# A change to a kernel

A Trainium2 kernel in raw Bass. Each change is traced through the code before it is run; then its result is given, and at the end why.

## The inputs

From the reference program:

~~~python
D_MODEL = 1024
BATCH = 1
SEQ = 256
DEPTH = 2
CTX_LEN = 256
GRID_W = 64
HEAD_DIM = 64
A_Q_HEADS = 6
A_KV_HEADS = 2
F_GROUPS = 4
F_GROUP_CH = 64
C_Q_HEADS = 6
C_KV_HEADS = 2
WINDOW = 128
Q_BLOCK = 128
ROPE_THETA = 10000.0
AXIS_ROT = HEAD_DIM // 2
D_FF = -(-8 * D_MODEL // (3 * 256)) * 256
NORM_EPS = 1e-6
NEG_INF = -1e30
Q_A_W = A_Q_HEADS * HEAD_DIM
KV_A_W = A_KV_HEADS * HEAD_DIM
F_W = F_GROUPS * F_GROUP_CH
Q_C_W = C_Q_HEADS * HEAD_DIM
KV_C_W = C_KV_HEADS * HEAD_DIM
IN_WIDTH = Q_A_W + 2 * KV_A_W + F_W + Q_C_W + 2 * KV_C_W
MIX_WIDTH = Q_A_W + F_W + Q_C_W
RMS_EPS = 1e-6
N_BRANCH = 3
A_HEADS = 6
A_WIDTH = A_HEADS * HEAD_DIM
A_BLOCK = 256
A_TOPK = 3
A_QCHUNK = 32
B_HEADS = 6
B_WIDTH = B_HEADS * HEAD_DIM
B_KV_DIM = HEAD_DIM
B_TOPK = 256
B_IDX_HEADS = 4
B_IDX_DIM = HEAD_DIM
B_QCHUNK = 128
C_GROUPS = ((128, 1), (512, 4), (2048, 16))
C_SLOTS = 4
C_HEADS = C_SLOTS * len(C_GROUPS)
C_WIDTH = C_SLOTS * HEAD_DIM
C_BLOCK = 128
def setup_inputs(seed=0):
    out = dict(first_inputs(seed))
    for name, value in second_inputs(seed + 1).items():
        if name != "x":
            out[name + "_2"] = value
    return out
def setup_inputs(seed=0):
    import zlib
    import numpy as np
    out = dict(_drawn_inputs(seed))
    spreads = {}
    factors = {'b_ada': 2.869,
     'g_mix': 3.531,
     'q_norm': 8.0,
     'k_norm': 8.0,
     'sink': 8.0,
     'norm_g_2': 3.952,
     'final_norm_g_2': 2.824}
    for name, (base, spread) in spreads.items():
        noise = np.random.default_rng([zlib.crc32(name.encode()), seed]).standard_normal(out[name].shape)
        drawn = base * np.exp(spread * noise) if base else spread * noise
        out[name] = jnp.asarray(drawn.astype(out[name].dtype))
    for name, factor in factors.items():
        out[name] = (out[name] * factor).astype(out[name].dtype)
    return out
~~~

## The kernel

This version passes the check below. Parts that the changes do not touch are left out, as marked.

~~~python
from contextlib import ExitStack
import numpy as np
import concourse.bass as bass
from concourse import mybir
ALU = mybir.AluOpType
ACT = mybir.ActivationFunctionType
AX = mybir.AxisListType
F32 = mybir.dt.float32
F32R = mybir.dt.float32r
P = 128
D = 1024
KC = D // P
HD = 64
SEQ = 256
NT = SEQ // P
# ... lines 16 to 46 left out
    dict(pieces=[(0, 512)], kind="qk", norm=False, chunk=0),
    dict(pieces=[(512, 768), (1536, 1792)], kind="qk", norm=False, chunk=4),
    dict(pieces=[(2756, 3268)], kind="qk", norm=False, chunk=13),
    dict(pieces=[(3268, 3780)], kind="qk", norm=False, chunk=17),
    dict(pieces=[(3780, 4292)], kind="qk", norm=False, chunk=21),
    dict(pieces=[(4292, 4676)], kind="v", off=452),
    dict(pieces=[(4676, 5060)], kind="v", off=836),
]
INDEX_AT = {3: (0, 0), 4: (0, 2), 5: (1, 0), 6: (1, 2)}
SV_A, SV_B, SV_IW, SV_C = 0, 384, 448, 452
GATE_UNITS = [[(1152, 1408)], [(1408, 1536), (2048, 2176)], [(2176, 2432)], [(5060, 5316)]]
MERGE_GATE = 5316
TURN_LAG = (3, 2)
HALF_GATES = [(1, 1) if i in (8, 9, 10, 11, 12) else (0, 1) if i == 18 else (1, 0) for i in range(19)]
GATES_BY = [sum(map(sum, HALF_GATES[0:i + 1])) // 2 for i in range(19)]
MERGE_BRANCHES = (0, 2, 1)
ADA_HEAD = [(0, b) for b in (0, 2, 1, 3)]
FIRST_UNITS = (2, 9)
ADA_BESIDE = [[(0, b) for b in range(4, 12)] + [(1, b) for b in range(4)],
              [(1, b) for b in range(4, 12)]]
def width(pieces):
    return sum(b - a for a, b in pieces)
def proj_jobs(blocks, tiles, kv_tiles=()):
    out = []
    for b, blk in enumerate(blocks):
        w = width(blk["pieces"])
        for t in list(tiles) + list(kv_tiles):
# ... lines 74 to 86 stand in the diff
        sbuf_top = [SBUF_BASE]
        def sb(name, shape, dt=F32):
            size = 4 * int(np.prod(shape[1:]))
            t = nc.alloc_sbuf_tensor_at(name, shape, dt, offset=sbuf_top[0])
            where[name] = sbuf_top[0]
            sbuf_top[0] += -(-size // 32) * 32
            return t
        def within(name, of, at, shape, dt=F32):
            return nc.alloc_sbuf_tensor_at(name, shape, dt, offset=where[of] + at)
        def sem(name):
            return ctx.enter_context(nc.semaphore(name))
        where = {}
        resid = sb("resid", [P, 2 * NT, D])
        scr = sb("scr", [P, 2 * NT, D])
        hTh = sb("hTh", [P, KC, 4 * P], F32R)
        hTl = sb("hTl", [P, KC, 4 * P], F32R)
        raw = sb("raw", [P, RING, UNIT])
        wh = sb("wh", [P, SPLIT, UNIT], F32R)
        wl = sb("wl", [P, SPLIT, UNIT], F32R)
        vals = sb("vals", [P, 2440])
        qkT = sb("qkT", [P, 25 * SEQ])
        work = sb("work", [P, 5376])
        ident = sb("ident", [P, P])
        identr = sb("identr", [P, P], F32R)
        sel = sb("sel", [P, 2 + 2 * P])
        rope1 = sb("rope1", [P, NT, 128])
# ... lines 113 to 147 left out
        ffh = within("ffh", "work", 0, [P, 2, 2, 512], F32R)
        ffl = within("ffl", "work", 8192, [P, 2, 2, 512], F32R)
        wmaskr = within("wmaskr", "wmask", 0, [P, NT, SEQ], F32R)
        masks2r = within("masks2r", "gates", 0, [P, 4, NT, SEQ], F32R)
        adar0 = within("adar0", "work", 8192, [P, 2, 512])
        crows = within("crows", "work", 16384, [16, P])
        grows = within("grows", "work", 16896, [56, P])
        silg = within("silg", "work", 16384, [P, 2, 512])
# ... lines 156 to 158 left out
        isc = work[:, 0:512].rearrange("p (t n) -> p t n", t=2)
        itmp = work[:, 512:768]
        hval = work[:, 0:1536].rearrange("p (s n) -> p s n", s=3)
        diag = qkT[:, 16 * SEQ:18 * SEQ].rearrange("p (t n) -> p t n", n=P)
        wtmp = work[:, 1536:2048]
        branch = work[:, 0:3072].rearrange("p (s g n) -> p s g n", s=2, g=3)
# ... lines 165 to 170 left out
        masks2 = gates[:, 0, :, :].rearrange("p b (m t n) -> p (b m) t n", m=2, t=NT)
# ... lines 172 to 180 left out
        def parts(n, w):
            return [x[:, n % SPLIT, 0:(UNIT // w) * w].rearrange("p (k w) -> p k w", w=w) for x in (wh, wl)]
        def norm_banks(step, l, stream):
            if step == "norm2":
                return (5, 6, 7, 3) if l else (4, 5, 3, 2)
            if stream == 1:
                return (5, 6, 7, 3) if step == "norm1" else (5, 6, 7, 4)
            if step == "norm1" and l == 1:
                return (4, 5, 6, 7)
            return (5, 6, 7, 2) if step == "norm1b" and l == 0 else (5, 6, 7, 3)
        def row_order(step, l):
            found = []
            for a_, b_ in [X, C] if step == "norm1" or (step == "norm1b" and l == 0) else [X]:
                if (step, l) == ("norm2", 1):
                    found.append([(a_, 0), (b_, 0), (a_, 1), (b_, 1)])
                elif step == "norm1b" or (step, l) == ("final", 1):
                    found.append([(a_, 0), (b_, 0), (a_, 1), (a_, None), (b_, 1), (b_, None)])
                elif (step, l) == ("norm1", 1):
                    found.append([(a_, 0), (a_, 1), (b_, 0), (a_, None), (b_, 1), (b_, None)])
                else:
                    found.append([(a_, 0), (a_, 1), (b_, 0), (b_, 1), (a_, None), (b_, None)])
            return found
        def ada_rows(la, b, n):
            return (adar0 if (la, b) in ADA_HEAD else adar)[:, n % 2, :]
        AGAIN, AGAIN_BANKS = {2: (0, 1, 2), 3: (3,)}, (7, 3, 4, 7)
        def gain(l, k):
# ... lines 207 to 224 stand in the diff
        gains_loaded = sem("gains_loaded")
        masks_loaded = sem("masks_loaded")
        unit_loaded = [sem(f"unit_loaded{i}") for i in range(RING)]
        out_stored = sem("out_stored")
        gates_free = sem("gates_free")
        setup_dve = sem("setup_dve")
        setup_pool = sem("setup_pool")
        setup_pe = sem("setup_pe")
        cols_ready = sem("cols_ready")
        csil_ready = sem("csil_ready")
        ada_half = sem("ada_half")
        bias_zeroed = sem("bias_zeroed")
        bias_loaded = sem("bias_loaded")
        ada_row = sem("ada_row")
        ada_spread_done = sem("ada_spread_done")
        ada_kept = sem("ada_kept")
        early_loaded = sem("early_loaded")
        lists_loaded = sem("lists_loaded")
        rows_loaded = [sem(f"rows_loaded{s}") for s in range(2)]
        mod_ready = sem("mod_ready")
        rstd_ready = sem("rstd_ready")
        xn_ready = sem("xn_ready")
        diag_ready = sem("diag_ready")
        hval_ready = sem("hval_ready")
        xnT_done = sem("xnT_done")
        hT_ready = sem("hT_ready")
# ... lines 251 to 284 left out
        masks_rounded = sem("masks_rounded")
# ... lines 286 to 307 left out
        program = [("ada", 0), ("norm1", 0), ("proj1", 0), ("att1", 0), ("wout1", 0), ("norm1b", 0), ("ffn", 0),
                   ("norm1", 1), ("proj1", 1), ("att1", 1), ("wout1", 1), ("norm1b", 1), ("ffn", 1)]
# ... lines 310 to 312 left out
        def tiles_of(l):
            return X + C if l == 0 else X
        def jobs1(l):
            return proj_jobs(FIRST_BLOCKS, tiles_of(l), () if l == 0 else C)
# ... lines 317 to 344 left out
        def pairs_second():
            found, last = [], []
            for kind in "AB":
                for j in range(3):
                    for t in X:
                        nk = (t + 1) * P
                        mask = (t * P, nk, masks2r[:, 0, t, t * P:nk]) if kind == "A" else (0, nk, wmaskr[:, t, 0:nk])
# ... lines 352 to 357 left out
            for j in range(2):
                for t in X:
                    nk = (t + 1) * P
                    at = [[SV_C + HD * (4 * g + 2 * j + x) for g in range(3)] for x in range(2)]
                    found.append(dict(
                        q=[[T2(13 + 2 * g + j, HD * x, t * P, nk) for x in range(2)] for g in range(3)],
                        k=[[T2(19 + 2 * g + j, HD * x, 0, nk) for x in range(2)] for g in range(3)],
                        masks=[(0, nk, masks2r[:, 1 + g, t, 0:nk]) for g in range(3)], nk=nk, sink=None,
# ... lines 366 to 370 left out
        for step, l in program:
            if step not in ("att1", "att2"):
                continue
            steps = pairs_first(l) if step == "att1" else pairs_second()
            for i, u in enumerate(steps):
                u["w"] = len(u["q"]) * u["nk"]
                u["turns"] = -(-2 * u["w"] // 512)
                u["step"], u["turn0"], u["pair"] = att_at["step"], att_at["turn"], att_at["pair"]
                att_at["step"] += 1
                att_at["turn"] += u["turns"]
                att_at["exp"] += 2 if u["sink"] is None else 3
# ... lines 382 to 387 left out
                else:
# ... lines 389 to 391 left out
                    if step == "att2" and steps[i - 1 - u["n"]]["kind"] == "M":
                        at = 2304 + 256 * u["n"]
                held = scr[:, 0, :] if step == "att1" and i % 4 == 3 else work[:, at:at + 1024 + 512 * (u["kind"] == "M")]
                u["score"] = held[:, 0:2 * u["w"]]
                u["probT"] = work[:, at_t:at_t + 2 * u["w"]].rearrange("p (c q) -> p c q", q=P)
# ... lines 397 to 401 left out
            att[step, l] = steps
        def pairs_until(step, l):
            return att[step, l][-1]["pair"] + 1
        def mixT(chunk, lo, hi, second):
            at = SEQ if second else 0
# ... lines 407 to 440 left out
        for step, l in program:
            if step in ("ada", "att1"):
                for n, (la, b) in enumerate(ADA_HEAD if step == "ada" else ADA_BESIDE[l]):
# ... lines 444 to 446 left out
                    if step == "ada" and n in (0, 3):
                        pieces = FIRST_BLOCKS[0]["pieces"]
                        done = (half_used, 1) if n == 0 else (group_done, len(tiles_of(l)))
                        plan(wide_loads(a["w_in"][l], pieces, len(units), n // 3), done[0],
                             plan_count.next(*done), 4 * width(pieces))
# ... lines 452 to 458 left out
            if step in ("wout1", "wout2"):
                tiles = tiles_of(l) if step == "wout1" else X
# ... lines 461 to 485 left out
            if step == "ffn":
                nt = len(tiles_of(l))
# ... lines 488 to 505 left out
        def _(sp):
# ... lines 507 to 568 left out
            while u < len(units):
                if u == ffn_first[1][0] + 35:
                    sp.wait_ge(gates_free, 1)
                    sp.dma_start(gates[:, 0, :, :], consts["masks2"]).then_inc(masks_loaded, 16)
# ... lines 573 to 582 left out
        def _(pe):
# ... lines 584 to 602 left out
            def ada_sums(la, b, at=None):
                n = ada_n[0]
                at = n % 2 if at is None else at
# ... lines 606 to 635 left out
            def turn_sums(l):
                row0[0], xn0[0] = c.now(hT_ready), c.now(xn_ready)
                c.next(hT_ready, 8)
                c.next(xn_ready, 4)
                for n in range(2):
# ... lines 641 to 644 left out
                    for kk, b in enumerate(norm_banks("norm2", l, 0)):
                        o = bank(b) if n == 0 else ps[b]
                        for x in range(2):
                            k = 2 * kk + x
                            mm = pe.transpose(o[:, SEQ * x + P * n:SEQ * x + P * n + P],
                                              resid[:, n, P * k:P * k + P], ident[:, :])
                        if n == 1:
                            mm.then_inc(xnT_done, 1)
                            freed[b] = (hT_ready, row0[0] + kk + 1)
            def turn_normed(pairs):
                pe.wait_ge(xn_ready, xn0[0] + 4)
                for kk in pairs:
                    b = AGAIN_BANKS[kk]
                    o = bank(b)
                    for x in range(4):
                        k, n = 2 * kk + x // 2, x % 2
                        mm = pe.transpose(o[:, P * x:P * x + P], xn2[:, n, P * k:P * k + P], ident[:, :])
                    mm.then_inc(xnT_done, 1)
                    freed[b] = (hT_ready, row0[0] + 4 + kk + 1)
# ... lines 664 to 697 left out
            row0, xn0, diag0 = [0], [0], [0]
            def turn_rows(step, l, s, pairs=range(KC // 2), tiles=(0, 1), by_tile=True):
                order = [(n, kk) for n in tiles for kk in pairs]
                if not by_tile:
                    order = [(n, kk) for kk in pairs for n in tiles]
                for n, kk in order:
                    pe.wait_ge(diag_ready, diag0[0] + 2 * s + n + 1)
                    b = norm_banks(step, l, s)[kk]
                    o = bank(b) if n == 0 else ps[b]
                    for x in range(2):
                        k = 2 * kk + x
# ... lines 709 to 711 left out
                    if n == 1:
                        mm.then_inc(xnT_done, 1)
                        freed[b] = (hT_ready, row0[0] + rows_place(step, l, s, kk))
            def norm(streams, step, l):
                row0[0], diag0[0] = c.now(hT_ready), c.now(diag_ready)
                c.next(hT_ready, 4 * streams)
                c.next(diag_ready, 2 * streams)
            def narrow(u, k0, k1, rhs, free, at=None, halves=(0, 1)):
                b = WIDE[pj[0] % 5] if at is None else at
                pj[0] += at is None
# ... lines 722 to 728 left out
                if halves[-1] == 1:
                    mm.then_inc(group_done, 1)
                    freed[b] = (free, c.next(free))
            def wide(us, groups, w, free, between=None, ring=WIDE, order=None, in_front={}, fresh=None):
                banks, arrived = [], 0
                for hf, n in order or [(hf, n) for hf in range(2) for n in range(len(groups))]:
# ... lines 735 to 752 left out
                    if hf == 1:
                        mm.then_inc(group_done, 1)
                        freed[banks[n]] = (free, c.next(free))
# ... lines 756 to 759 left out
            def rows_at(step, l, s, k):
                pe.wait_ge(hT_ready, row0[0] + rows_place(step, l, s, k // 2))
            def turn(n_chunks, source, free=tp_evac):
# ... lines 763 to 768 left out
                freed[b] = (free, c.next(free))
            def proj(blocks, jobs, ring, fresh):
# ... lines 771 to 779 left out
                def turn_roped(leave=0):
                    while len(ready) > leave:
                        v, slot, lo, chunks = ready.pop(0)
                        pe.wait_ge(roped_ready, v)
                        for c0 in range(0, chunks, 4):
                            turn(min(4, chunks - c0), lambda n: roped[:, slot, lo + P * (c0 + n):lo + P * (c0 + n) + P])
                def between_halves(b):
                    if blocks is SECOND_BLOCKS:
# ... lines 788 to 790 left out
                    if blocks is SECOND_BLOCKS and b in AGAIN:
                        turn_normed(AGAIN[b])
                    if blocks is SECOND_BLOCKS and b - 1 in INDEX_AT:
                        index_scores(*INDEX_AT[b - 1])
                def turns_in_front(b):
                    if blocks is SECOND_BLOCKS:
# ... lines 797 to 800 left out
                at = SEQ if blocks is SECOND_BLOCKS else 0
# ... lines 802 to 819 left out
            def attention(steps, second, beside, vals_ready):
                lag = TURN_LAG[second]
                def logits(u):
# ... lines 823 to 826 left out
                    for g, mask in enumerate(u["masks"]):
# ... lines 828 to 830 left out
                        if mask is not None:
# ... lines 832 to 838 left out
                def turn_probs(u):
                    pe.wait_ge(prob_ready, 2 * u["step"] + 2)
                    for n in range(u["turns"]):
# ... lines 842 to 849 left out
                def values(u):
# ... lines 851 to 861 left out
                    if u["n"] == 1:
                        freed[at] = (gated, u["gate1"]) if second else (mix_split, u["pair"] + 1)
                for i in range(len(steps) + lag + 1):
                    if i < len(steps):
                        if steps[i]["kind"] == "B" and steps[i - 1]["kind"] != "B":
                            pe.wait_ge(picks_done, c.next(picks_done, 2))
                        logits(steps[i])
                    if 0 <= i - lag < len(steps):
                        turn_probs(steps[i - lag])
                    next(beside, None)
                    if i == lag + 1:
                        pe.wait_ge(evac_act, vals_ready)
                    if 0 <= i - lag - 1 < len(steps):
                        values(steps[i - lag - 1])
# ... lines 876 to 917 left out
            def ffn(l):
                tiles = tiles_of(l)
# ... lines 920 to 937 left out
                def first_gate_up():
                    for s in range(nt // 2):
                        for kind in range(2):
                            have_parts(f0 + kind)
                            hi, lo = parts(split_of[f0 + kind], 256)
                            for f in range(2):
                                at = slice(SEQ * s, SEQ * s + SEQ)
                                if s == 0 and 2 * kind + f not in norm_banks("norm1b", l, 0):
                                    bank(2 * kind + f)
                                for k in range(KC):
                                    if kind == 0 and f == 0:
                                        rows_at("norm1b", l, s, k)
# ... lines 950 to 954 left out
                                if nt == 4 and (s, kind, f) == (0, 1, 0):
                                    turn_rows("norm1b", l, 1, by_tile=False)
# ... lines 957 to 1013 left out
            for step, l in program:
                if step == "ada":
                    start_up()
                if step in ("norm1", "norm1b") and (step, l) != ("norm1", 0):
                    if (step, l) != ("norm1b", 0):
                        norm({"norm1": 2, "norm1b": 1}[step], step, l)
                        turn_rows(step, l, 0, by_tile=step == "norm1b")
# ... lines 1021 to 1028 left out
                if step == "att1":
                    if l == 0:
                        pe.wait_ge(consts_loaded, 16 * N_LATER)
                        pe.wait_ge(masks_rounded, 1)
                    pe.wait_ge(tp_evac, c.now(tp_evac))
                    attention(att[step, l], False, paced(beside_first(l), *beside_slots(l)), c.now(evac_act))
                if step == "gates2":
                    ready2[0] = c.now(evac_act)
                    pj[0] = 0
                    pe.wait_ge(hT_ready, row0[0] + 8)
                    for _ in GATE_UNITS:
                        gate_groups()
                if step == "att2":
                    if l == 0:
                        pe.wait_ge(masks_rounded, 2)
                    pe.wait_ge(tp_evac, c.now(tp_evac))
                    attention(att[step, l], True, merge_gates(), ready2[0])
                if step == "wout1":
# ... lines 1047 to 1052 left out
                    if l == 0:
                        norm(2, "norm1b", 0)
                        in_last = {(1, 3, 2): lambda: turn_rows("norm1b", 0, 0, by_tile=False)}
                    wout(tiles_of(l), lambda n, t: mixT(n, P * t, P * t + P, False), in_first={(1, 0): last_mixed},
# ... lines 1057 to 1072 left out
        def _(act):
# ... lines 1074 to 1080 left out
            def norm_rows(s, step, l):
                for t, hf in row_order(step, l)[s]:
                    if hf is not None:
# ... lines 1084 to 1089 left out
            n_split, n_used, passed = [0], [0], [1]
            def split_ahead(ahead=SPLIT):
                while n_split[0] < min(n_used[0] + ahead, barriers[passed[0]]):
                    w = n_split[0]
                    u, m, _, _ = splits[w]
                    act.wait_ge(*loaded(u))
                    if w >= SPLIT:
                        act.wait_ge(*splits[w - SPLIT][2:])
                    act.activation(wh[:, w % SPLIT, 0:m], raw[:, u % RING, 0:m], ACT.Copy).then_inc(hi_ready, 1)
                    n_split[0] += 1
# ... lines 1100 to 1176 left out
            def attention(steps, splits_at, second, four_at=()):
# ... lines 1178 to 1184 left out
                def probs(i):
                    u, s = steps[i], i % 4
                    act.wait_ge(shift_ready, u["step"] + 1)
                    if i >= u["score_after"]:
                        act.wait_ge(turned, steps[i - u["score_after"]]["turn1"])
                    for x in range(2):
                        act.activation(u["score"][:, x * u["w"]:x * u["w"] + u["w"]], u["logits"][:, x, :], ACT.Exp,
                                       bias=shift[:, s, x:x + 1], scale=SCALE, accum_out=total[:, s, x:x + 1])\
                            .then_inc(exp_done, 1)
                    if u["sink"] is not None:
                        act.activation(sunk[:, s, :], sunk[:, s, :], ACT.Exp).then_inc(exp_done, 1)
                def keep_turned(j):
                    u = steps[j]
                    if j >= 2:
                        act.wait_ge(pv_done, u["step"] - 1)
                    flat = u["probT"].rearrange("p c q -> p (c q)")
                    for n in range(u["turns"]):
                        m = min(512, 2 * u["w"] - 512 * n)
                        act.wait_ge(turned, u["turn0"] + n + 1)
                        act.activation(flat[:, 512 * n:512 * n + m], ps[TURN[(u["turn0"] + n) % 2]][:, 0:m], ACT.Copy)\
                            .then_inc(probT_ready, 1)
                def lead(j):
                    u = steps[j]
                    if u["n"] == 0:
                        return
                    hi, _ = mixT(u["chunk"], u["tok"], u["tok"] + SEQ, second)
                    if second:
                        act.wait_ge(gated, u["gate1"])
                        act.activation(hi, mixv[:, u["pair"] % 2, :], ACT.Copy).then_inc(mix_lead, 1)
                    else:
                        act.wait_ge(pv_done, u["step"] + 1)
# ... lines 1216 to 1227 stand in the diff
                        keep_gate()
                    if 2 * i in four_at:
                        four_half(four_at.index(2 * i))
                    if 0 <= i - behind < len(steps):
                        lead(i - behind)
                    if 2 * i + 1 in four_at:
# ... lines 1234 to 1240 stand in the diff
                act.activation(four[:, 0, :], ps[BESIDE], ACT.Copy).then_inc(four_evac, 1)
            def four_half(n):
                if n % 2:
                    four_led(n // 2)
                else:
                    four_evacuated()
            def four_led(n):
                t0, cc = n // 2 * 2, n % 2
                act.wait_ge(four_done, c.next(four_done))
                act.activation(hTh[:, 3 + cc, P * t0:P * t0 + SEQ], ps[BESIDE][:, 0:SEQ], ACT.Copy).then_inc(four_lead, 1)
            def norm(streams, which, l, step):
                done, row0 = c.now(xnT_done), c.now(hT_ready)
                c.next(xnT_done, 4 * streams)
                c.next(hT_ready, 4 * streams)
                def lead_rows(s, pairs):
                    for kk in pairs:
                        act.wait_ge(xnT_done, done + 4 * s + kk + 1)
                        o = ps[norm_banks(step, l, s)[kk]]
                        for x in range(2):
                            k = 2 * kk + x
                            h, i = hTh[:, k, SEQ * s:SEQ * s + SEQ], o[:, SEQ * x:SEQ * x + SEQ]
                            act.activation(h, i, ACT.Identity, bias=mod[:, l, 3 * which, k, s:s + 1],
                                           scale=scl[:, l, which, k, s:s + 1]).then_inc(hTh_ready, 1)
# ... lines 1264 to 1272 stand in the diff
                if (step, l) == ("norm1", 0):
                    norm_rows(0, step, l)
                    split_ahead(1)
                    act.wait_ge(mod_ready, 1)
                    lead_rows(0, (0, 1))
                    norm_rows(1, step, l)
                    lead_rows(1, (0, 1))
                    split_ahead(2)
                    act.wait_ge(mod_ready, 2)
                    lead_rows(0, (2, 3))
                    lead_rows(1, (2, 3))
                    return
                for s in range(streams):
                    split_ahead(1 + s)
                    norm_rows(s, step, l)
                    split_ahead(1 + s)
                    if s == 0:
                        act.wait_ge(mod_ready, 2 * l + which + 2)
                    lead_rows(s, (0, 1))
                    if step == "norm1" and s == 0:
                        split_ahead(2)
                    lead_rows(s, (2, 3))
                split_ahead()
            turned0 = [0]
            def lead_pairs(pairs, banks, at, scale):
                for kk in pairs:
                    act.wait_ge(xnT_done, turned0[0] + kk + 1)
                    for x in range(2):
                        k = 2 * kk + x
                        act.activation(hTh[:, k, at:at + SEQ], ps[banks[kk]][:, SEQ * x:SEQ * x + SEQ], ACT.Copy,
# ... lines 1303 to 1305 left out
            def norm2(l):
# ... lines 1307 to 1315 left out
                c.next(hT_ready, 8)
# ... lines 1317 to 1339 left out
            def ffn(l):
                nt = len(tiles_of(l))
                f0, g0, _ = ffn_first[l]
                a0 = c.now(actv_ready)
                def lead(u, j):
# ... lines 1345 to 1348 left out
                    act.wait_ge(s, v + (8 if s is gu_done else 4 * nt) * j)
# ... lines 1350 to 1371 left out
            for step, l in program:
                if step == "norm1":
                    norm(2, 0, l, step)
                if step == "norm1b":
                    norm(len(tiles_of(l)) // 2, 1, l, step)
# ... lines 1377 to 1384 left out
                if step == "att1":
                    attention(att[step, l], splits_beside(step, l), False,
                              [slot_of(ada_slots(l) + n, *beside_slots(l)) for n in range(2 * n_four(l))])
                if step in ("wout1", "wout2"):
                    tiles = tiles_of(l) if step == "wout1" else X
# ... lines 1390 to 1418 left out
                if step == "ffn":
                    ffn(l)
                    for t in tiles_of(l):
                        rows_from[t] = [(resid_ready, c.next(resid_ready)) for _ in range(2)]
        @block.vector
        def _(dve):
# ... lines 1425 to 1429 left out
            def own(ins, s):
                ins.then_inc(s, 1)
                dve.wait_ge(s, c.next(s))
            n_split, n_used, passed = [0], [0], [1]
            def split_ahead(ahead=SPLIT):
                while n_split[0] < min(n_used[0] + ahead, barriers[passed[0]]):
                    rest(splits[n_split[0]][0], 0)
                    n_split[0] += 1
# ... lines 1438 to 1444 left out
            own(dve.tensor_copy(cols[:, 0:16], ps[2][:, 0:16]), cols_ready)
            ada_n, spread_at = [0], []
            def ada_take(la, b, at=None):
# ... lines 1448 to 1452 left out
                o = ps[n % 2 if at is None else at]
                if b // 2 in (2, 5):
                    dve.wait_ge(bias_loaded, 32 * (la + 1))
                    own(dve.tensor_tensor(adar[:, n % 2, :], o, gates[:, 0, b // 6, 512 * (b % 2):512 * (b % 2) + 512],
                                          ALU.add), ada_row)
                else:
                    own(dve.tensor_copy(ada_rows(la, b, n), o), ada_row)
                ada_n[0] += 1
            def gate_keep(s, k, hf, at):
                dve.wait_ge(ada_spread_done, c.next(ada_spread_done))
                own(dve.tensor_copy(gates[:, s, k // 3, 512 * hf:512 * hf + 512], ps[at]), ada_kept)
            def ada_keep(la, b, at=2):
# ... lines 1465 to 1472 left out
                own(dve.tensor_tensor(mod[:, la, k, 4 * hf:4 * hf + 4, :], modp[:, :, :],
                                      bcols[:, r:r + 4].unsqueeze(2).broadcast_to([P, 4, 2]), ALU.add), ada_kept)
                if la == 0 and k == 1:
                    half = slice(4 * hf, 4 * hf + 4)
                    own(dve.scalar_tensor_tensor(
# ... lines 1478 to 1480 left out
                elif b in (3, 9):
                    n, g0 = b // 6, (16, 32)[b // 6]
                    own(dve.scalar_tensor_tensor(
# ... lines 1484 to 1489 left out
                    dve.tensor_scalar(diag[:, t, :], ident[:, :], rstd[:, t:t + 1], None, ALU.mult)\
                        .then_inc(diag_ready, 1)
            def start_up():
                make_diag(0)
                ada_take(*ADA_HEAD[0], 0)
                split_ahead(1)
                dve.wait_ge(setup_pe, 2)
                link(dve.tensor_copy(bcols[:, :], ps[4][:, 64:160]))
                link(dve.tensor_copy(cols[:, 16:72], ps[4][:, 0:56]))
                own(dve.tensor_tensor(cols[:, 64:72], cols[:, 64:72], cols[:, 48:56], ALU.mult), cols_ready)
                ada_keep(*ADA_HEAD[0], 0)
                ada_take(*ADA_HEAD[1], 1)
                ada_keep(*ADA_HEAD[1])
            def ada_beside(blocks):
                for la, b in blocks:
                    ada_take(la, b, BESIDE)
                    yield
                    ada_keep(la, b, BESIDE)
                    yield
                    if la == 0 and b // 2 in (2, 5):
                        gate_keep(1, b // 2, b % 2, BESIDE)
                        yield
            in_norm = []
            def norm(streams, which, l, step):
                def rows(s, pairs):
                    at = slice(SEQ * s, SEQ * s + SEQ)
# ... lines 1516 to 1522 stand in the diff
                            slot = hval[:, 0, :]
                            dve.wait_ge(hTh_ready, c.next(hTh_ready, 2))
                            p_ = ps[norm_banks(step, l, s)[kk]]
                            for x in range(2):
                                k = 2 * kk + x
                                dve.tensor_scalar(slot[:, SEQ * x:SEQ * x + SEQ], p_[:, SEQ * x:SEQ * x + SEQ],
                                                  scl[:, l, which, k, s:s + 1], mod[:, l, 3 * which, k, s:s + 1],
                                                  ALU.mult, ALU.add).then_inc(dve_chain, 1)
                            dve.wait_ge(dve_chain, c.next(dve_chain, 2))
                        own(dve.tensor_tensor(hTl[:, 2 * kk:2 * kk + 2, at], slot.rearrange("p (k n) -> p k n", k=2),
                                              hi.bitcast(F32), ALU.subtract), hT_ready)
                if (step, l) == ("norm1", 0):
                    rows(0, (0, 1))
                    ada_take(*ADA_HEAD[2], 1)
                    ada_keep(*ADA_HEAD[2])
                    make_diag(1)
                    rows(1, (0,))
                    ada_take(*ADA_HEAD[3], 2)
                    rows(1, (1,))
                    split_ahead(2)
                    ada_keep(*ADA_HEAD[3], 5)
                    rows(0, (2, 3))
                    rows(1, (2, 3))
                    return
                for s in range(streams):
                    if (step, l) == ("norm1b", 1):
# ... lines 1549 to 1557 left out
                    if (step, l, s) == ("norm1b", 0, 0):
# ... lines 1559 to 1561 left out
            def low_pairs(pairs, banks, at, scale):
                for kk in pairs:
                    dve.wait_ge(hTh_ready, c.next(hTh_ready, 2))
                    for x in range(2):
                        k = 2 * kk + x
                        ins = dve.scalar_tensor_tensor(
                            out=hTl[:, k, at:at + SEQ], in0=ps[banks[kk]][:, SEQ * x:SEQ * x + SEQ], scalar=scale(k),
                            in1=hTh[:, k, at:at + SEQ].bitcast(F32), op0=ALU.mult, op1=ALU.subtract)
                    own(ins, hT_ready)
# ... lines 1571 to 1579 left out
            def rows_normed():
                for t in X:
                    dve.wait_ge(first_root, t + 1)
                    for hf in range(2):
                        r = resid[:, t, 512 * hf:512 * hf + 512]
                        link(dve.scalar_tensor_tensor(out=r, in0=r, scalar=rstd[:, t:t + 1],
                                                      in1=grow[:, 0, 512 * hf:512 * hf + 512], op0=ALU.mult,
                                                      op1=ALU.mult))
            def head_squares(n, lo, hi):
                h = (hi - lo) // HD
                dve.wait_ge(sq_ready, c.next(sq_ready))
                link(dve.tensor_reduce(hss[:, n % 2, 0:h], rcos[:, n % 2, lo:hi].rearrange("p (h d) -> p h d", d=HD),
                                       AX.X, ALU.add))
                own(dve.tensor_scalar(hss[:, n % 2, 0:h], hss[:, n % 2, 0:h], 1.0 / HD, EPS, ALU.mult, ALU.add),
                    hms_ready)
            def proj(blocks, jobs, first, l):
                nq = 0
                n_normed = sum(blocks[b].get("norm", False) for b, _, _, _ in jobs)
                for b, t, lo, hi in jobs:
                    blk = blocks[b]
                    c.next(evac_act)
                    if t == 0 or (t == 1 and (first or b == 0)):
                        n_used[0] += 1
                        split_ahead()
                    if first and l and (b, t) == (0, 2):
                        split_ahead(3)
                    if t == 0 and not first and b in AGAIN:
                        low_normed(l, AGAIN[b])
                    if blk["kind"] != "qk":
# ... lines 1609 to 1618 stand in the diff
                    s = nq % 2
                    src = rs[:, s, lo:hi]
                    nh = (hi - lo) // HD
                    dve.wait_ge(evac_act, c.now(evac_act))
                    if blk["norm"]:
                        if nq == 0:
                            head_squares(0, lo, hi)
                        if nq + 1 < n_normed:
                            head_squares(nq + 1, *jobs[nq + 1][2:])
                        dve.wait_ge(hrs_ready, c.next(hrs_ready))
                        v = src.rearrange("p (h d) -> p h d", d=HD)
                        link(dve.tensor_tensor(v, v, hrs[:, s, 0:nh].unsqueeze(2).broadcast_to([P, nh, HD]), ALU.mult))
                        if lo == 0:
                            q = rs[:, s, 0:384].rearrange("p (h d) -> p h d", d=HD)
                            link(dve.tensor_tensor(q, q, qkg[:, 0, l, :].unsqueeze(1).broadcast_to([P, 6, HD]),
                                                   ALU.mult))
                        k = rs[:, s, 384:512].rearrange("p (h d) -> p h d", d=HD)
                        own(dve.tensor_tensor(k, k, qkg[:, 1, l, :].unsqueeze(1).broadcast_to([P, 2, HD]), ALU.mult),
                            hnormed)
                    if nq >= 2:
                        dve.wait_ge(tp_done, tp_of[s])
                    roped_in = t in X
                    if roped_in:
                        table = (rope1 if first else rope2)[:, t, 64:128]
                        v = src.rearrange("p (h d) -> p h d", d=HD)
                        w = rsin[:, lo:hi].rearrange("p (h d) -> p h d", d=HD)
# ... lines 1645 to 1662 left out
                    for n, (s0, s1, dst, pat) in enumerate(segs):
                        def view(x):
                            return x.rearrange(pat["pattern"], v=2, g=3) if pat else x
                        if roped_in:
                            ins = dve.tensor_tensor(dst, view(rcos[:, s, s0:s1]), view(rsin[:, s0:s1]), ALU.add)
# ... lines 1668 to 1671 left out
                        else:
                            own(ins, roped_ready)
# ... lines 1674 to 1692 left out
            def attention(steps, second, splits_at, beside=None):
                def shifts(i):
                    u, s = steps[i], i % 4
                    dve.wait_ge(qk_done, u["step"] + 1)
                    link(dve.tensor_reduce(smax[:, s, :], u["logits"], AX.X, ALU.max))
                    if u["sink"] is None:
# ... lines 1699 to 1705 left out
                def shares(i):
                    u, s = steps[i], i % 4
                    dve.wait_ge(exp_done, u["exp1"])
                    if u["sink"] is not None:
                        link(dve.tensor_tensor(total[:, s, :], total[:, s, :], sunk[:, s, :], ALU.add))
                    dve.reciprocal(share[:, s, :], total[:, s, :]).then_inc(share_ready, 1)
                def keep_mixed(j):
                    u = steps[j]
                    if u["n"] == 0:
                        return
                    hi, lo = mixT(u["chunk"], u["tok"], u["tok"] + SEQ, second)
                    dve.wait_ge(mix_lead, u["pair"] + 1)
                    o = mixv[:, u["pair"] % 2, :] if second else ps[OUT][:, 0:SEQ]
                    own(dve.tensor_tensor(lo, o, hi.bitcast(F32), ALU.subtract), mix_split)
                def gate(j):
                    u = steps[j]
                    if u["n"] == 1:
                        dve.wait_ge(evac_act, gsil_kept[0])
                        dve.wait_ge(pv_done, u["step"] + 1)
                        own(dve.tensor_tensor(mixv[:, u["pair"] % 2, :], ps[OUT][:, 0:SEQ],
                                              gsil[:, u["chunk"], :], ALU.mult), gated)
                n, gates_split = len(steps), 0
                for i in range(n + 5):
                    if second and 0 <= i - 4 < n:
                        gate(i - 4)
                    if not second and 0 <= i - 5 < n:
# ... lines 1732 to 1738 left out
                    if second and 0 <= i - 5 < n:
# ... lines 1740 to 1742 left out
                    if i in splits_at:
                        ahead, lift = splits_at[i]
                        passed[0] += lift
                        split_ahead(ahead)
                    if second:
# ... lines 1748 to 1754 left out
            def beside_first(l):
                yield from ada_beside(ADA_BESIDE[l])
                for n in range(n_four(l)):
# ... lines 1758 to 1760 left out
                    own(dve.tensor_tensor(hTl[:, 3 + cc, n0:n0 + SEQ], ps[BESIDE][:, 0:SEQ],
# ... lines 1762 to 1769 left out
            def deliver(t, hf, gated, between=None):
                o = group_bank(WIDE)
                r = resid[:, t, 512 * hf:512 * hf + 512]
                if gated:
# ... lines 1774 to 1776 left out
                    own(dve.tensor_tensor(r, r, wtmp, ALU.add), evac_dve)
                else:
                    own(dve.tensor_tensor(r, o[:, :], r, ALU.add), evac_dve)
# ... lines 1780 to 1802 left out
            def ffn(l):
                tiles = tiles_of(l)
# ... lines 1805 to 1845 left out
                def gated_down(tiles_):
                    for n in tiles_:
                        t = tiles[n]
                        for hf in range(2):
# ... lines 1850 to 1861 left out
                            own(dve.tensor_tensor(r, r, y, ALU.add), resid_ready)
# ... lines 1863 to 1893 left out
            def index_part(t, h0):
                n = (t + 1) * P
                acc = isc[:, t, 0:n]
                for h in (h0, h0 + 1):
                    o = score_bank()
                    own(dve.tensor_scalar(itmp[:, 0:n] if h else acc, o[:, 0:n], 0.0, iw16[:, t, h:h + 1],
# ... lines 1900 to 1902 left out
            def index_picks():
                for t in X:
                    n = (t + 1) * P
                    acc = isc[:, t, 0:n]
                    link(dve.tensor_tensor(acc, acc, masks2r[:, 0, t, 0:n].bitcast(F32), ALU.add))
# ... lines 1908 to 1913 left out
                    own(dve.scalar_tensor_tensor(out=wmaskr[:, t, 0:n], in0=acc, scalar=-NEG,
                                                 in1=masks2r[:, 0, t, 0:n].bitcast(F32), op0=ALU.mult, op1=ALU.add), picks_done)
                    yield
            def merge(l):
                pj[0] = 0
                def remainder(p):
# ... lines 1920 to 1922 left out
                    own(dve.tensor_tensor(mml[:, at, :], m, mmh[:, at, :].bitcast(F32), ALU.subtract), merged_ready)
                for p in range(4):
                    for n, br in enumerate(MERGE_BRANCHES):
# ... lines 1926 to 1931 left out
                        own(dve.tensor_tensor(branch[:, p % 2, n, :], o[:, :], mgate[3 * p + br], ALU.mult), evac_dve)
                    dve.wait_ge(branch_sum, c.next(branch_sum))
                    own(dve.tensor_tensor(branch[:, p % 2, 2, :], branch[:, p % 2, 0, :], branch[:, p % 2, 2, :],
# ... lines 1935 to 1937 left out
            def final():
                for t in X:
                    dve.wait_ge(rstd_ready, c.next(rstd_ready))
                    for hf in range(2):
                        half = slice(512 * hf, 512 * hf + 512)
                        own(dve.scalar_tensor_tensor(out=scr[:, t, half], in0=resid[:, t, half], scalar=rstd[:, t:t + 1],
                                                     in1=grow[:, 1, half], op0=ALU.mult, op1=ALU.mult), final_ready)
            for step, l in program:
                if step == "ada":
                    start_up()
                if step == "norm1":
                    norm(2, 0, l, step)
                    if l == 0:
# ... lines 1951 to 1953 left out
                        own(dve.tensor_copy(wmaskr[:, :, :], wmask[:, :, :]), masks_rounded)
                if step == "norm1b":
                    norm(len(tiles_of(l)) // 2, 1, l, step)
# ... lines 1957 to 1975 left out
                if step == "att1":
                    attention(att[step, l], False, splits_beside(step, l, len(att[step, l]) + 4),
                              paced(beside_first(l), *beside_slots(l)))
# ... lines 1979 to 1981 left out
                if step == "wout1":
                    wout(tiles_of(l), True)
# ... lines 1984 to 1992 left out
        def _(pool):
# ... lines 1994 to 2005 left out
            def inv_sqrt(step, l):
                for n, order in enumerate(row_order(step, l)):
                    if n and step == "norm1" and l:
                        add_gated()
                    for t, hf in order:
                        if hf is None:
# ... lines 2012 to 2078 left out
            def attention(steps):
                for i, u in enumerate(steps):
# ... lines 2081 to 2086 left out
            for step, l in program:
# ... lines 2088 to 2095 left out
                if step == "norm1b":
                    inv_sqrt(step, l)
                    rows[0] += 2 * len(tiles_of(l))
                    pool.wait_ge(hT_ready, rows[0])
                    pool.memset(scr[:, 0:len(tiles_of(l)), :], 0.0).then_inc(yzero, 1)
# ... lines 2101 to 2119 left out
                if step in ("wout1", "wout2"):
                    c.next(evac_dve, 2 * len(tiles_of(l) if step == "wout1" else X))
# ... lines 2122 to 2124 left out
def tables():
# ... lines 2126 to 2153 left out
    return {
        "ident": np.eye(P, dtype=f), "sel": sel, "rope1": rope(ang1), "rope2": rope(ang2),
        "wmask": np.ascontiguousarray(mask(np.abs(dist) <= 128)),
        "masks2": np.ascontiguousarray(m2.reshape(P, 2, 1024)),
# ... lines 2158 to 2180 left out
~~~

## The check

Each version is built for the chip and then run in the instruction-level simulator with its race detector on. The run must end, and the outputs must be finite and agree with the reference within bounds. A version can fail by a data race, a semaphore race, a deadlock, NaN or inf, wrong values, a read of memory that it has not written, or a refusal by the build. The simulator fills memory that was never written with NaN and refuses most reads of bytes that still belong to an earlier tile.

## Change 1, to the kernel above

~~~diff
--- before.py
+++ after.py
@@ -74,13 +74,17 @@
             lo = 384 if t in kv_tiles and blk["kind"] == "qk" else 0
             out.append((b, t, lo, w))
     return out
-def paced(work, n_work, n_slots):
+def work_slots(n_work, n_slots, sparse):
+    free = list(range(1, sparse, 2)) + list(range(sparse, n_slots))
+    return [free[-(-(n + 1) * len(free) // n_work) - 1] for n in range(n_work)]
+def paced(work, n_work, n_slots, sparse):
+    at = set(work_slots(n_work, n_slots, sparse))
     for k in range(n_slots):
-        if (k + 1) * n_work // n_slots > k * n_work // n_slots:
+        if k in at:
             next(work)
         yield
-def slot_of(n, n_work, n_slots):
-    return -(-(n + 1) * n_slots // n_work) - 1
+def slot_of(n, n_work, n_slots, sparse):
+    return work_slots(n_work, n_slots, sparse)[n]
 def build_program(nc, a, consts, out):
     ctx = ExitStack()
     with ctx:
@@ -207,18 +211,22 @@
             at = 56 + k if l else 64 + k
             return cols[:, at:at + 1]
         def from_act(step, l, s):
+            if (step, l, s) == ("norm1b", 0, 0):
+                return (1, 2, 3)
             return (3,) if (step, l, s) == ("norm1", 1, 0) else (1, 3)
+        def value_slot(kk):
+            return hval[:, (0, 1, 0, 2)[kk], :]
         def rows_place(step, l, s, kk):
             if (step, l) == ("norm1", 0):
                 return 4 * (kk // 2) + 2 * s + kk % 2 + 1
             return 4 * s + kk + 1
         def splits_beside(step, l, second=None):
             done = slot_of(ada_slots(l) - 1, *beside_slots(l)) // 2 + 1
-            return {done: (1, 1), (done + 2 if second is None else second): (2, 0)}
+            return {done: (1, 1), done + 2: (2, 0)} if second is None else {done + 1: (1, 1), second: (2, 0)}
         def n_four(l):
             return 4 if l == 0 else 2
         def beside_slots(l):
-            return ada_slots(l) + 2 * n_four(l), 2 * (6 * len(tiles_of(l)) + 4) - 3 * l
+            return ada_slots(l) + 2 * n_four(l), 2 * (6 * len(tiles_of(l)) + 4) - 3 * l, 8
         def ada_slots(l):
             return sum(3 if la == 0 and b // 2 in (2, 5) else 2 for la, b in ADA_BESIDE[l])
         consts_loaded = sem("consts_loaded")
@@ -1216,12 +1224,11 @@
                         act.activation(hi, ps[OUT][:, 0:SEQ], ACT.Copy).then_inc(mix_lead, 1)
                 behind, lag = 4, TURN_LAG[second]
                 for i in range(len(steps) + behind):
-                    if i in splits_at:
-                        ahead, lift = splits_at[i]
-                        passed[0] += lift
-                        split_ahead(ahead)
+                    wide_turns = second and 0 <= i - lag < len(steps) and steps[i - lag]["turns"] == 3
                     if 0 <= i - lag < len(steps):
                         keep_turned(i - lag)
+                    if wide_turns:
+                        split_ahead()
                     if i < len(steps):
                         probs(i)
                     if second and HALF_GATES[min(i, 18)][0] and sum(map(sum, HALF_GATES[0:i])) % 2:
@@ -1234,7 +1241,11 @@
                         four_half(four_at.index(2 * i + 1))
                     if second and GATES_BY[min(i, 18)] - (i == 18) > gate:
                         keep_gate()
-                    if second:
+                    if i in splits_at:
+                        ahead, lift = splits_at[i]
+                        passed[0] += lift
+                        split_ahead(ahead)
+                    if second and not (0 <= i + 1 - lag < len(steps) and steps[i + 1 - lag]["turns"] == 3):
                         split_ahead()
             def four_evacuated():
                 act.wait_ge(four_done, c.next(four_done))
@@ -1264,9 +1275,11 @@
                         if kk in from_act(step, l, s):
                             if s and kk in from_act(step, l, 0):
                                 act.wait_ge(hT_ready, row0 + rows_place(step, l, 0, kk))
+                            if kk == 2:
+                                act.wait_ge(hT_ready, row0 + rows_place(step, l, s, 0))
                             for x in range(2):
                                 k = 2 * kk + x
-                                act.activation(hval[:, 1 + kk // 2, SEQ * x:SEQ * x + SEQ],
+                                act.activation(value_slot(kk)[:, SEQ * x:SEQ * x + SEQ],
                                                o[:, SEQ * x:SEQ * x + SEQ], ACT.Identity,
                                                bias=mod[:, l, 3 * which, k, s:s + 1],
                                                scale=scl[:, l, which, k, s:s + 1]).then_inc(hval_ready, 1)
@@ -1516,7 +1529,7 @@
                     for kk in pairs:
                         hi = hTh[:, 2 * kk:2 * kk + 2, at]
                         if kk in from_act(step, l, s):
-                            slot = hval[:, 1 + kk // 2, :]
+                            slot = value_slot(kk)
                             c.next(hTh_ready, 2)
                             dve.wait_ge(hval_ready, c.next(hval_ready, 2))
                         else:
@@ -1609,10 +1622,10 @@
                         if t == 1 and not first:
                             n_used[0] += 1
                             split_ahead()
-                            if b == 1 and l == 0:
-                                rows_normed()
-                                dve.wait_ge(masks_loaded, 16)
-                                own(dve.tensor_copy(masks2r[:, :, :, :], masks2), masks_rounded)
+                        if (b, t, l) == (7, 0, 0):
+                            dve.wait_ge(masks_loaded, 16)
+                            own(dve.tensor_copy(masks2r[:, :, :, :], masks2), masks_rounded)
+                            rows_normed()
                         if b >= 7:
                             next(picks)
                         continue
~~~

### Trace

1. The hunks, in order.
 - `work_slots`, `paced` and `slot_of` replace the even spreading of side work by a list `free` (odd slots below `sparse`, then all slots).
 - `from_act` gives ACT pairs (1, 2, 3) for ("norm1b", 0, 0). `value_slot` maps pairs to `hval` slots (0, 1, 0, 2).
 - `splits_beside` shifts DVE's first key to `done + 1`; `beside_slots` returns a third value, 8.
 - ACT `attention`: the `splits_at` block moves to the end of the iteration, and the split of `second` goes behind `keep_turned` where a step has 3 turns.
 - ACT `lead_rows`: a wait on `hT_ready` for kk == 2, and the write to `value_slot(kk)`. DVE `rows` reads `value_slot(kk)`.
 - DVE `proj`: `masks2r` rounding and `rows_normed` move from (b 1, t 1) to (b 7, t 0, l 0).

2. Slot counts. For l = 0, `ADA_BESIDE[0]` holds 12 blocks. Blocks (0, 4), (0, 5), (0, 10) and (0, 11) take 3 slots, the other 8 take 2, so `ada_slots` is 28 and `n_work` is 36. `n_slots` is 2 * (24 + 4) = 56. `free` is [1, 3, 5, 7] plus 8..55, 52 entries. The index ceil((n+1)*52/36) - 1 gives 1, 2, 4 for n = 0, 1, 2 (slots 3, 5, 8), 25 for n = 17 (slot 29), and 51 for n = 35 (slot 55). Since 52 > 36 no index repeats, so the set has 36 members and no work is dropped.
 For l = 1: 16 + 4 = 20 work, 32 - 3 = 29 slots, 25 entries. n = 0 gives slot 3, n = 10 gives index 13, slot 17, n = 19 gives slot 28. Also distinct. All printed callers use `*beside_slots(l)`, so the added parameter reaches them.

3. Does every engine still meet the same side work? `four_at` for l = 0 uses n = 28..35: indices 41, 43, 44, 46, 47, 49, 50, 51, hence slots 45, 47, 48, 50, 51, 53, 54, 55. ACT tests `2 * i` and `2 * i + 1` for i up to 27, so 55 is reached at i = 27. For l = 1 the slots are 25, 26, 27, 28, reached at i = 12, 13, 13, 14 of 16 iterations. Evacuations and leads alternate by list index, so none is lost or swapped. PE and DVE consume generators under the same `at` set.

4. `splits_beside`. l = 0: n = 27 has index 40, slot 44, so `done` is 23. ACT gets {23, 25}, inside its range 0..27. DVE gets {24, 28}, and its loop `range(n + 5)` ends at 28. l = 1: n = 15 has index 19, slot 23, `done` 12. ACT gets {12, 14} within 0..15; DVE gets {13, 16} within 0..16. Could two DVE keys coincide and lose an entry? 24 is not 28 and 13 is not 16.

5. Does the later split make a cycle? At l = 0 ACT reaches its split after i = 23's `keep_turned(20)`, `probs(23)`, `lead(19)` and the four lead at slot 47. `lead(19)` waits for `pv_done` of step 19, which PE issues in iteration 23 (lag 3 plus 1). PE's `turn_probs(20)` comes before it. Freeing `OUT` for pair (18, 19) needs `keep_mixed(17)`, which DVE does at i = 22. DVE blocks on the split only at i = 24, after `keep_mixed(19)` at the head of that iteration. So ACT at 23 depends on nothing that DVE does behind its own split. The last ada slot, 44, is PE iteration 22, which is before ACT's split. At l = 1 ACT's slot 25 evacuation precedes its split at i = 12; it needs PE iteration 12 and earlier DVE slots, while DVE's split is at 13. No cycle.

6. ACT `second` splits. When `steps[i + 1 - lag]` has 3 turns, the trailing `split_ahead` is skipped and iteration i + 1 runs it behind `keep_turned`. Turn counts: three heads with nk 256 give 2 * 768 = 1536, so 3 turns; nk 128 gives 768, so 2. Is one skipped for good? For the last step, index len - 1, the skip is at i = len and the late call at i = len + 1, inside `len + 4`. The condition in one iteration is exactly the one tested in the next.
 Could the delay block PE before `turn_probs(i + 1 - lag)`? The split is `SPLIT` units in front of those used, and `n_used` rises only with kept gates, so it serves a later gate unless `SPLIT` were 1. `SPLIT`'s value and DVE's matching lines are left out; the printed `split_ahead(2)` and `split_ahead(3)` calls show several are held ahead. No cycle appears in the printed lines.

7. `hval` slots for ("norm1b", 0, 0), stream 0. DVE takes pair 0 into `hval[:, 0, :]`, then its `tensor_tensor` reads the slot and raises `hT_ready` to row0 + 1. ACT fills slot 1 for pair 1, then for pair 2 waits `row0 + rows_place(step, l, s, 0)`, which is row0 + 1, before writing slot 0. Is that increment certainly pair 0's? DVE's `own` waits after each pair and pairs are taken in order, so yes. Pair 2's write of slot 0 is therefore after the read.

8. The reading side. DVE's pair 2 now takes the `from_act` branch: `c.next(hTh_ready, 2)` keeps the count, then it waits for `hval_ready` of 2 more. ACT produces two per pair for 1, 2, 3, so six counts against six. The `hTh` activations precede the `hval` ones on ACT, whose queue the Trainium skill calls strict FIFO; the same order serves pairs 1 and 3. For other steps `value_slot` gives 1 and 2 for pairs 1 and 3, equal to the former `1 + kk // 2`.
 Stream 1: DVE writes slot 0 only after its own pair 2 subtraction, through `own`. ACT writes slots 1 and 2 after `hT_ready` at row0 + 2 and row0 + 4, since pairs 1 and 3 are also in stream 0's set. Pair 2 of stream 1 is DVE's own again. Slot 0 closes.
 Can ACT's wait hang? DVE's pair 0 needs only `hTh_ready` of pair 0, which ACT issued earlier. Bank 7 of pair 2 is now read by ACT alone, and PE's reuse still waits on `hT_ready`.

9. Moved rounding. `index_picks` reads `masks2r[:, 0, t, 0:n]` from the first `next(picks)`, at b >= 7. The new block stands before that call, at b = 7, t = 0, and `own` waits for the copy. PE's mask reads in att2 sit behind `masks_rounded` 2 at l = 0. `index_part` as printed reads only the score bank and `iw16`.
 The new test lacks `not first`. Could it fire in proj1, long before `masks_loaded`? `if b >= 7: next(picks)` beside it has no such guard either, and would be reached in proj1 if a value block there had index 7. The first projection's width is 1536, about three blocks of 512, so it has no block 7.

10. Moved `rows_normed`. It writes `resid` in place from `rstd` and `grow`. Raw readers include PE's `turn_sums` transposes and whatever makes `xn2`; `low_normed` at b = 2 and 3 follows them, so a write at b = 7 is later than both. Does a reader need the normed rows earlier? The block signals only through `link`, and the printed readers on DVE (`deliver`, `final`) are later there. The next rewriting of `rstd` and the memory of `grow` are in lines left out; the next printed norm step follows proj2. No conflict is shown.

11. Weighing. No printed line yields a race, a lost slot or a cycle. The riskiest new access is ACT's write of `hval` slot 0 for pair 2, closed by `act.wait_ge(hT_ready, row0 + rows_place(step, l, s, 0))`. What stays open is the unseen life of `rstd` and `grow`, and the size of `SPLIT`. The forecast is a pass.

Verdict before the run: it passes the check (chance of passing: 82 in 100).

### Result

The version passed the check. It also gave the right result on a Trainium2 chip.

## Why change 1 passed

A near version read memory that it had not written, or went out of bounds:

~~~text
RuntimeError: Attempt to read data for sbuf tensor masks2r_101 (id: 58) accessed memory that's potentially conflicting with
  - gates_67 (line 94, 
~~~

From that version to this one:

~~~diff
--- before.py
+++ after.py
@@ -1623,8 +1623,8 @@
                             n_used[0] += 1
                             split_ahead()
-                            if b == 7 and l == 0:
-                                rows_normed()
-                                dve.wait_ge(masks_loaded, 16)
-                                own(dve.tensor_copy(masks2r[:, :, :, :], masks2), masks_rounded)
+                        if (b, t, l) == (7, 0, 0):
+                            dve.wait_ge(masks_loaded, 16)
+                            own(dve.tensor_copy(masks2r[:, :, :, :], masks2), masks_rounded)
+                            rows_normed()
                         if b >= 7:
                             next(picks)
~~~

The change could most easily break where the rounding of the second masks moves in DVE's `proj`. `masks2r` is declared over `gates`: `within("masks2r", "gates", 0, [P, 4, NT, SEQ], F32R)`. Until `own(dve.tensor_copy(masks2r[:, :, :, :], masks2), masks_rounded)` has run, those bytes were last written under `gates`. The first printed reader on DVE is `index_picks`, which adds `masks2r[:, 0, t, 0:n].bitcast(F32)` and is driven by `next(picks)` under `if b >= 7`.

In the near version the copy sat under `if b == 7 and l == 0`, inside `if t == 1 and not first`. For block 7 the t = 0 job reached `next(picks)` before the t = 1 job reached the copy. The message says exactly this: a read of `masks2r_101` met bytes that conflict with `gates_67`. It does not name the instruction; `index_picks` at t = 0 is the likely one.

Here `(b, t, l) == (7, 0, 0)` stands outside the t = 1 branch and ahead of `next(picks)`, and `own` waits for the copy before DVE goes on. Putting the copy in front of `rows_normed()` changes only their order. The rule, that most reads under one name of bytes last written under another are refused, comes from the message and the stated check.

The trace in hindsight. The forecast was right. Step 9 decided it: it placed the copy in front of the first `next(picks)` and cited `own`. It did not say that `masks2r` lies over `gates`, which is what the near version's message turns on.

The recounts agree: 28 and 36 work items, 52 and 25 entries, slots 44 and 23, `done` 23 and 12, six `hval_ready` counts against six.

Step 6 rested on the unseen value of `SPLIT` and on DVE lines left out. Step 10 rested on the unseen life of `rstd` and `grow`. Step 9's "has no block 7" for the first projection was argued from its width, since `FIRST_BLOCKS` is left out. The passing run settles these doubts for this version in the simulator, and its right result on the chip agrees.

To carry over. When the write that fills an aliased view moves to a later job of a loop, find the first job that reads the view and check that the write stands before that read, in an earlier trip or within the same trip, outside any branch that only a later trip takes.
